# A change to a kernel

A Trainium2 kernel in Tile. Each change is traced through the code before it is run; then its result is given, and at the end why.

## The inputs

From the reference program:

~~~python
D_MODEL = 2048
BATCH = 1
SEQ = 256
DEPTH = 1
S5_WIDTH = D_MODEL // 2
S5_GROUP = 16
S5_GROUPS = S5_WIDTH // S5_GROUP
S5_STATE = 64
S5_DT_MIN = 0.001
S5_DT_MAX = 0.1
DN_HEADS = 8
DN_DK = 128
DN_DV = 128
DN_QK_WIDTH = DN_HEADS * DN_DK
DN_V_WIDTH = DN_HEADS * DN_DV
DN_CONV = 4
DN_CHUNK = 64
DN_DT_MIN = 0.001
DN_DT_MAX = 0.1
FFN_DIM = 5632
FFN_CONV = 3
NORM_EPS = 1e-6
OFF_U = S5_WIDTH
OFF_QKV = OFF_U + 2 * DN_QK_WIDTH + DN_V_WIDTH
OFF_Z = OFF_QKV + DN_V_WIDTH
OFF_BETA = OFF_Z + DN_HEADS
OFF_ALPHA = OFF_BETA + DN_HEADS
OFF_GS = OFF_ALPHA + D_MODEL
N_IN = OFF_GS + D_MODEL
SPLITS = [OFF_U, OFF_QKV, OFF_Z, OFF_BETA, OFF_ALPHA, OFF_GS]
GRID_W = 64
CTX_LEN = 256
D_MIX = D_MODEL
D_ATTN = D_MIX // 2
D_RWKV = D_MIX - D_ATTN
HEAD_DIM = 64
N_HEADS_A = D_ATTN // HEAD_DIM
N_KV_HEADS = 4
GQA_GROUP = N_HEADS_A // N_KV_HEADS
WINDOW = 128
BLOCK = 128
BAND = BLOCK + 2 * WINDOW
ROPE_BASE = 10000.0
RWKV_HEAD = 64
N_HEADS_R = D_RWKV // RWKV_HEAD
def setup_inputs(seed=0):
    out = dict(first_inputs(seed))
    for name, value in second_inputs(seed + 1).items():
        if name != "x":
            out[name + "_2"] = value
    return out
def setup_inputs(seed=0):
    import zlib
    import numpy as np
    out = dict(_drawn_inputs(seed))
    spreads = {}
    factors = {'mix_norm_w': 4.271,
     's5_log_dt': 38.352,
     's5_a_re': 64.0,
     's5_a_im': 38.128,
     's5_b_re': 52.584,
     's5_b_im': 54.912,
     's5_c_re': 53.32,
     's5_c_im': 53.736,
     'dn_norm_w': 8.0,
     'ffn_norm_w': 3.855,
     'final_norm_w': 2.742,
     'ada_b_2': 2.781,
     'norm1_g_2': 5.249,
     'norm2_g_2': 26.113,
     'attn_sink_2': 8.0,
     'w_up_2': 13.557,
     'k_k_2': 200.0,
     'k_a_2': 5.173,
     'lnx_g_2': 172.43,
     'lnx_b_2': 200.0,
     'w0_2': 3.664}
    for name, (base, spread) in spreads.items():
        noise = np.random.default_rng([zlib.crc32(name.encode()), seed]).standard_normal(out[name].shape)
        drawn = base * np.exp(spread * noise) if base else spread * noise
        out[name] = jnp.asarray(drawn.astype(out[name].dtype))
    for name, factor in factors.items():
        out[name] = (out[name] * factor).astype(out[name].dtype)
    return out
~~~

## The kernel

This version passes the check below. Parts that the changes do not touch are left out, as marked.

~~~python
import itertools
from contextlib import ExitStack
import numpy as np
import concourse.bass as bass
import concourse.tile as tile
from concourse import mybir
from concourse._compat import with_exitstack
F32 = mybir.dt.float32
F32R = mybir.dt.float32r
BF16 = mybir.dt.bfloat16
AF = mybir.ActivationFunctionType
ALU = mybir.AluOpType
# ... lines 13 to 42 left out
def _constants():
# ... lines 44 to 63 left out
    return np.concatenate([c[n].astype(np.float32) for n, _ in _CS], axis=1)
class Feat:
    def __init__(self, tiles):
        self.tiles = tiles
# ... lines 68 to 71 left out
class Kern:
# ... lines 73 to 78 left out
        self.ps = mk("ps", 1, space=PSUM)
        self.pd = mk("dr", 1, space=DRAM)
        self.n = 0
        self.ada = None
        self.N4, self.NQ, self.N2, self.NE, self.N1, self.NW, self.NWR, self.NWL = 20, 11, 8, 5, 5, 3, 2, 2
    def feat(self, n, name, dt=F32):
        return Feat([self.t4([128, 4, 256], dt, name=f"{name}{i}") for i in range(n // 4)])
# ... lines 86 to 91 left out
    def t4(self, shape, dt=F32, name="t4"):
        return self.pb.tile(shape, dt, tag="b4", name=name, bufs=self.N4)
    def tq(self, shape, dt=F32, name="tq"):
        return self.pb.tile(shape, dt, tag="q4", name=name, bufs=self.NQ)
    def t2(self, shape, dt=F32, name="t2"):
# ... lines 97 to 103 left out
    def pm(self, shape, name="pm"):
        return self.ps.tile(shape, F32, tag="m", name=name, bufs=4)
    def pacc(self, name="acc"):
        return self.ps.tile([128, 2, 256], F32, tag="acc", name=name, bufs=3)
# ... lines 108 to 115 left out
    def setup(self):
# ... lines 117 to 125 left out
        for nm, v in (("e6", EPS), ("e12", EPS * EPS), ("e6x128", 128 * EPS), ("lnx", 64e-5), ("hpi", float(np.pi / 2))):
            t = self.pc.tile([128, 1], F32, name="eps_" + nm)
            nc.vector.memset(t, v)
            self.eps[nm] = t
# ... lines 130 to 132 left out
        nc.scalar.activation(th, cc, AF.Tanh, scale=0.5)
# ... lines 134 to 139 left out
        self.ada = itertools.chain(self.ada_rows(16, 32, 1), self.ada_cols(), self.ada_rows(16, 32))
    def ada_tile(self, src):
        w = self.pw.tile([128, 512], F32, tag="wa", name="w_ada", bufs=3)
        self.nc.sync.dma_start(w, src)
        return w
    def ada_cols(self):
# ... lines 146 to 151 left out
        for i, (sb, kt, g) in enumerate(steps):
            if kt == g == 0:
                ps = self.ps.tile([128, 512], F32, tag="ada", name="ada_ps", bufs=1)
# ... lines 155 to 162 left out
            nc.scalar.copy(m.rearrange("p a b -> p (a b)"), ps)
# ... lines 164 to 174 left out
        self.ada = itertools.chain(self.ada_rows(32, 64), self.ada_rows(64, 80))
# ... lines 176 to 183 left out
                ps = self.ps.tile([128, 512], F32, tag="ada", name="ada_c", bufs=1)
# ... lines 185 to 204 left out
        self.ada = self.ada_rows(80, 96)
# ... lines 206 to 208 left out
    def wchunk(self, src, kb, w):
# ... lines 210 to 212 left out
        r = self.pw.tile([128, 2, 512], F32R, tag="wr", name="wr", bufs=self.NWR)
        l = self.pw.tile([128, 2, 512], F32R, tag="wl", name="wl", bufs=self.NWL)
        nc.scalar.copy(r[:, :kb, :w], t[:, :kb, :w])
# ... lines 216 to 252 left out
    def split(self, hh, ll, src):
        self.nc.scalar.copy(hh, src)
        self.nc.vector.tensor_tensor(ll, src, hh.bitcast(F32), ALU.subtract)
    def sumsq(self, x, scale=None, nk=16):
        nc = self.nc
        ps = self.pm([128, 256], name="ss")
        for kt in range(nk):
            sq = self.t1([128, 256], name="sq")
            if scale is None:
                nc.scalar.activation(sq, x(kt), AF.Square)
            else:
                nc.scalar.activation(sq, x(kt), AF.Square, scale=scale(kt))
# ... lines 265 to 268 left out
        nc.scalar.copy(part, ps)
# ... lines 270 to 272 left out
    def rsqrt(self, ps, scale, bias, name="rs", out=None):
        nc = self.nc
        s = self.t1([128, 256], name="sqrt")
        nc.scalar.activation(s, ps, AF.Sqrt, scale=scale, bias=bias)
# ... lines 277 to 279 left out
    def h_alloc(self, nm, n=16):
        return self.feat(n, nm + "h", F32R), self.feat(n, nm + "l", F32R)
# ... lines 282 to 291 left out
    def qkv(self):
        nc = self.nc
        self.KQ = [self.t4([128, 2, 2, 256], name=f"KQ{i}") for i in range(4)]
# ... lines 295 to 297 left out
        def evac_at(blk):
            def evac(i, ps):
                j0 = blk * 4 + i * 2
                t = self.te([128, 2, 256], name="conv")
                for j in range(2):
                    jj = j0 + j
                    nc.scalar.activation(t[:, j], ps[:, j], AF.Copy, scale=cw[:, 72 + jj:73 + jj])
# ... lines 305 to 309 left out
                nc.scalar.activation(th, t, AF.Tanh)
# ... lines 311 to 322 left out
    def inv_norms(self, sqs, N, kind, bias, scale=1.0, floor=None, s=None, ps=None):
# ... lines 324 to 326 left out
        rows = slice(0, 32 * min(n, 4))
        ps = self.pm([128, N], name="ns") if ps is None else ps
# ... lines 329 to 332 left out
        if floor is not None:
            src = self.t2([128, N], name="nsf")
            nc.vector.tensor_scalar(src, ps, floor, None, ALU.max)
        if s is None:
            s = self.t2([128, N], name="nsq")
        if callable(bias):
            bias(s, src)
        else:
            nc.scalar.activation(s[rows], src[rows], AF.Sqrt, scale=scale, bias=bias if bias == 0.0 else bias[rows])
# ... lines 342 to 350 left out
    def l2(self, half):
        nc = self.nc
        KQ = lambda h: self.KQ[half * 2 + h // 2][:, h % 2]
        def sq(h):
            def f():
                t = self.t2([128, 512], name="l2sq")
# ... lines 357 to 359 left out
        def root(s, src):
            nc.scalar.activation(s[:, :256], src[:, :256], AF.Sqrt, bias=self.eps["e6"])
            nc.scalar.activation(s[:, 256:], src[:, 256:], AF.Sqrt, scale=128.0, bias=self.eps["e6x128"])
# ... lines 363 to 367 left out
    def beta_alpha(self):
        nc = self.nc
        slab, used = self.t4([128, 1024], name="dn_small"), [0]
# ... lines 371 to 379 left out
        self.dense(self.a["w_in"], 16, 5120, 16, self.hh, self.hl, lambda i, ps: nc.scalar.copy(ba, ps[:16, 0]))
        ps = self.pm([128, 4, 16], name="ba_t")
# ... lines 382 to 389 left out
        nc.scalar.activation(th, BA[:, :, 0:8], AF.Tanh, scale=0.5)
# ... lines 391 to 397 left out
        nc.scalar.activation(e, ab, AF.Exp, scale=-1.0)
# ... lines 399 to 430 left out
    def decay(self):
# ... lines 432 to 441 left out
        for i in range(2):
# ... lines 443 to 445 left out
            s8 = slice(i * 8, i * 8 + 8)
# ... lines 447 to 460 left out
        for h in range(2):
# ... lines 462 to 469 left out
            qe = self.t4([128, 4, 256], name="qe")
# ... lines 471 to 475 left out
    def inv(self, N):
# ... lines 477 to 479 left out
        L2 = self.t2([128, 16, 2, 16], name="invL2")
# ... lines 481 to 488 left out
        R = self.t1([128, 16, 16], name="invR")
        nc.gpsimd.memset(R, 0.0)
        nc.gpsimd.memset(R.rearrange("p s t -> p (s t)")[:, ::17], 1.0)
        tmp = self.t2([128, 512], name="invtmp")
# ... lines 493 to 511 left out
        for X, Z, nm in ((R.rearrange("p s t -> p t s"), L2, "invDT"), (R, tmp, "invD")):
            Z = Z if nm == "invDT" else tmp.rearrange("p (t b s) -> p t b s", t=16, b=2)
            nc.scalar.activation(Z[:, :, 0], X, AF.Copy, scale=b2[:, 0:1])
            v.tensor_scalar(Z[:, :, 1], X, b2[:, 1:2], None, ALU.mult)
            d = self.t2([128, 16, 32], name=nm)
# ... lines 517 to 520 left out
    def merge(self, N, dT, dN, alloc=None):
# ... lines 522 to 524 left out
        q32 = [slice(32 * q, 32 * q + 32) for q in range(4)]
# ... lines 526 to 535 left out
        b1 = self.t2([128, U, 32], name="invB1")
        nc.scalar.copy(b1, p1)
# ... lines 538 to 549 left out
        bt = self.t2([128, U, 32], name="invBT")
        nc.scalar.copy(bt[q32[1]], p4[q32[1]])
# ... lines 552 to 556 left out
        for q in range(4):
            o = 32 * (q % 2)
            nc.scalar.copy(DT[q32[q], :, o:o + 32], dT[q32[q]])
# ... lines 560 to 562 left out
    def deltanet(self):
# ... lines 564 to 569 left out
        for j in range(4):
            ps = self.pm([128, 4, 128], name="dn_sc")
            for c in range(4):
                cs = slice(c * 64, c * 64 + 64)
                for e in range(2):
                    kq = K(2 * j + e)
                    nc.tensor.matmul(ps[64 * e:64 * e + 64, c], lhsT=kq[:, 0, cs], rhs=kq[:, :, cs], start=True,
                                     stop=True)
            sj = slice(j * 4, j * 4 + 4)
# ... lines 579 to 583 left out
        for j in range(4):
            sj = slice(j * 4, j * 4 + 4)
# ... lines 586 to 595 left out
        S = self.tq([128, 8, 128], name="dn_S")
        oT = [self.tq([128, 4, 256], name=f"dn_o{i}") for i in range(2)]
        for c in range(4):
            cs = slice(c * 64, c * 64 + 64)
            if c == 0:
                X = lambda j: VB[j // 2][:, j % 2 * 4]
            else:
                p1 = self.pm([128, 4, 128], name="dn_p1")
                Xt = self.t2([128, 4, 128], name="dn_X")
                for j in range(4):
                    for e in range(2):
                        nc.tensor.matmul(p1[64 * e:64 * e + 64, j], lhsT=K(2 * j + e)[:, 0, cs], rhs=S[:, 2 * j + e],
# ... lines 608 to 613 left out
            po = [self.pm([128, 4, 64], name="dn_po") for _ in range(2)] if c else [None, None]
            if c:
                for e in range(2):
                    for j in range(4):
                        nc.tensor.matmul(po[e][:, j], lhsT=S[:, 2 * j + e], rhs=self.qe[e][:, j, cs], start=j == 0,
                                         stop=False)
            p2 = self.pm([128, 4, 128], name="dn_p2")
            for j in range(4):
                for e in range(2):
                    h = slice(64 * e, 64 * e + 64)
                    nc.tensor.matmul(p2[h, j], lhsT=DT[h, j * 4 + c], rhs=X(j)[h], start=True, stop=True)
            vn = self.t2([128, 4, 128], name="dn_vn")
            nc.scalar.copy(vn, p2)
            if c < 3:
                for e in range(2):
                    h = slice(64 * e, 64 * e + 64)
                    Se = S.rearrange("p (j e) v -> p e j v", e=2)[:, e]
# ... lines 631 to 640 left out
            for e in range(2):
                h = slice(64 * e, 64 * e + 64)
# ... lines 643 to 646 left out
                nc.scalar.copy(oT[e][:, :, cs], po[e])
        self.oT = oT
    def z_gate(self):
        nc = self.nc
        self.zT = self.feat(8, "dn_z")
        def evac_at(blk):
            def evac(i, ps):
                th = self.te([128, 2, 256], name="zth")
                nc.scalar.activation(th, ps, AF.Tanh, scale=0.5)
# ... lines 656 to 680 left out
    def u_proj(self):
        nc = self.nc
        self.uT = self.feat(8, "s5_u")
        for blk in range(2):
            def evac(i, ps, blk=blk):
                j = blk * 4 + i * 2
                nc.scalar.copy(self.uT.pair(j), ps)
            self.dense(self.a["w_in"], 16, blk * 512, 512, self.hh, self.hl, evac)
    def expm1(self, x):
# ... lines 690 to 699 left out
        cs = [1.0 / f for f in (5040.0, 720.0, 120.0, 24.0, 6.0, 2.0)]
        v.tensor_scalar(p, r, cs[0], cs[1], ALU.mult, ALU.add)
        for c in cs[2:]:
# ... lines 703 to 718 left out
    def s5_setup(self):
# ... lines 720 to 744 left out
        nc.scalar.activation(sh, red, AF.Sin, scale=0.5)
        nc.scalar.activation(ab, red, AF.Abs)
        nc.scalar.activation(ch, ab, AF.Sin, scale=-0.5, bias=self.eps["hpi"])
# ... lines 748 to 773 left out
        bk = lambda ap: ap.unsqueeze(2).to_broadcast([128, 32, 32])
        v.tensor_tensor(tm, cT[1], bk(ki), ALU.mult)
        v.tensor_tensor(CP[0], cT[0], bk(kr), ALU.mult)
        v.tensor_tensor(CP[1], tm, CP[0], ALU.subtract)
        v.tensor_tensor(CP[0], CP[0], tm, ALU.subtract)
        v.tensor_tensor(tm, cT[1], bk(kr), ALU.mult)
        v.tensor_tensor(CN, cT[0], bk(ki), ALU.mult)
        v.scalar_tensor_tensor(CN, CN, -1.0, tm, ALU.mult, ALU.subtract)
        self.CP, self.CN = CP, CN
        ph, pl = t("ph"), t("pl")
        v.tensor_scalar(ph, phi, 384.0, None, ALU.add)
        v.tensor_scalar(ph, ph, 384.0, None, ALU.subtract)
        v.tensor_tensor(pl, phi, ph, ALU.subtract)
# ... lines 787 to 789 left out
        r = self.t2([128, 32, 16], name="s5_r")
        for w, mul in ((0, 16.0), (1, 1.0)):
# ... lines 792 to 796 left out
            v.scalar_tensor_tensor(r, io, mul, bt(pl), ALU.mult, ALU.mult)
            v.tensor_tensor(f, f, r, ALU.add)
    def s5(self):
# ... lines 800 to 805 left out
        for i8 in range(8):
            py = self.pm([128, 256], name="s5_py")
            bT = self.pb.tile([128, 2, 128], F32, tag="w_up", name="s5_b", bufs=1)
            nc.sync.dma_start(bT, self.a["s5_bT"][:, :, i8])
            for q0 in (0, 2):
                i = i8 * 4 + q0
                f = self.t2([128, 2, 16, 16], name="s5_f")
                r = self.t2([128, 2, 16, 16], name="s5_r")
# ... lines 814 to 819 left out
                nc.scalar.activation(ts_, ts_, AF.Sin, scale=PI2)
                nc.scalar.activation(tc_, tc_, AF.Sin, scale=-PI2, bias=self.eps["hpi"])
                rows = [slice(32 * (q0 + e), 32 * (q0 + e) + 32) for e in range(2)]
                pws = [self.pm([128, 2, 256], name="s5_pw") for _ in range(2)]
# ... lines 824 to 827 left out
                for e in range(2):
# ... lines 829 to 836 left out
                    V = self.t2([128, 2, 256], name="s5_v")
# ... lines 838 to 855 left out
    def dn_proj(self):
        nc = self.nc
        self.mdn = self.feat(16, "mdn")
        for blk in range(4):
            ths = []
            def ev_g(i, ps):
                th = self.te([128, 2, 256], name="gdth")
                nc.scalar.activation(th, ps, AF.Tanh, scale=0.5)
# ... lines 864 to 870 left out
    def gs_gate(self):
        nc = self.nc
        self.gs = self.feat(16, "gs")
        for blk in range(4):
            def ev(i, ps, blk=blk):
                j = blk * 4 + i * 2
                nc.scalar.activation(self.gs.pair(j), ps, AF.Tanh, scale=0.5)
            self.dense(self.a["w_in"], 16, 5136 + blk * 512, 512, self.hh, self.hl, ev)
    def glu(self):
# ... lines 880 to 882 left out
        for blk in range(4):
            ths = []
            def ev_b(i, ps):
                th = self.te([128, 2, 256], name="glth")
                nc.scalar.activation(th, ps, AF.Tanh, scale=0.5)
                ths.append(th)
            def ev_a(i, ps, blk=blk):
# ... lines 890 to 894 left out
                for k in range(2):
                    nc.scalar.activation(mh(j + k), t[:, k], AF.Copy, scale=0.5)
# ... lines 897 to 925 left out
    def ffn(self, up_blocks, down, acc, acc_last=None, before_last=None):
        nsl = FF // 512
        cur = None
        for s in range(nsl + 1):
            val, nxt = up_blocks(s) if s < nsl else None, None
            if val is not None and (cur is None or s == nsl - 1):
                nxt = tuple(self.t4([128, 4, 256], F32R, name=f"hid{i}") for i in range(2))
# ... lines 933 to 935 left out
            if cur is not None:
                ph, pl = cur
                for blk in range(4):
# ... lines 939 to 944 left out
                    self.dense(down, 4, blk * 512, 512, lambda k: ph[:, k], lambda k: pl[:, k], ev, r0=(s - 1) * 4)
            if val is not None and nxt is None:
                nxt = tuple(self.t4([128, 4, 256], F32R, name=f"hid{i}") for i in range(2))
# ... lines 948 to 951 left out
    def ffn1(self):
# ... lines 953 to 958 left out
        def up(s):
            acts = []
            def conv(i, ps, base):
                t = self.te([128, 2, 256], name="fconv")
                for j in range(2):
                    jj = base + s * 4 + i * 2 + j
                    w = lambda k: cw[:, k * 88 + jj:k * 88 + jj + 1]
                    nc.scalar.activation(t[:, j], ps[:, j], AF.Copy, scale=w(2))
# ... lines 967 to 970 left out
            def ev_a(i, ps):
                t = conv(i, ps, 0)
                h = self.te([128, 2, 256], name="fth")
                nc.scalar.activation(h, t, AF.Tanh)
# ... lines 975 to 982 left out
                                             lambda i, ps: ev_v(i, ps, th, tl))
        def acc(s, j, ps):
            d = self.x1.pair(j)
            v.tensor_tensor(d, d, ps, ALU.add)
        self.ffn(up, self.a["ffn_down"], acc)
    def mid_norms(self):
        nc = self.nc
        v = nc.vector
        x = self.x1
        fw = self.P("final_norm_w")
        ss = self.pm([128, 2, 256], name="ss")
        for kt in range(16):
            sq = self.t1([128, 256], name="sq")
            nc.scalar.activation(sq, x(kt), AF.Square)
            g = kt % 4
            o = ss[32 * g:32 * g + 32]
            nc.tensor.matmul(o[:, 0], lhsT=self.w2e[:, kt:kt + 1].to_broadcast([128, 32]), rhs=sq, start=kt < 4,
                             stop=False)
            nc.tensor.matmul(o[:, 1], lhsT=self.ones[:, 0:32], rhs=sq, start=False, stop=kt >= 12)
        r = []
        for i in range(2):
            part = self.t1([128, 256], name="sspart")
            nc.scalar.copy(part, ss[:, i])
            tot = self.pm([128, 256], name="sstot")
            nc.tensor.matmul(tot, lhsT=self.ones, rhs=part, start=True, stop=True)
            if i == 0:
                r = self.rsqrt(tot, 1.0 / (32 * D), self.eps["e12"])
            else:
                self.s1 = part
                nc.scalar.copy(part, tot)
        hh, hl = self.h_alloc("h")
        self.norm_split(x, lambda kt: self.gfw[:, kt:kt + 1], lambda kt: self.mod[:, 0, kt:kt + 1], r, hh, hl)
        self.hh, self.hl = hh, hl
    def x2_spill(self):
        nc = self.nc
        x = self.x1
        fw = self.P("final_norm_w")
        r = self.rsqrt(self.s1, 1.0 / (32 * D), self.eps["e6"])
        self.x2d = self.pd.tile([D, T], F32, name="x2d")
        xd = self.x2d.rearrange("(k p) t -> p k t", p=128)
        for i, t in enumerate(x.tiles):
            for k in range(4):
                kt = i * 4 + k
                nc.vector.scalar_tensor_tensor(x(kt), x(kt), fw[:, kt:kt + 1], r, ALU.mult, ALU.mult)
            nc.sync.dma_start(xd[:, i * 4:i * 4 + 4], t)
    def mod1(self):
        self.gs1 = self.tiny([128, 2, 16], name="gs1")
        for w in range(2):
            self.nc.vector.scalar_tensor_tensor(self.gs1[:, w], self.mod[:, w, 16:32], 1.0, self.P("norm1_g"), ALU.add,
                                                ALU.mult)
        fw = self.P("final_norm_w")
        self.gfw, self.w2e = self.tiny([128, 16], name="gfw"), self.tiny([128, 16], name="w2e")
        self.nc.vector.tensor_tensor(self.gfw, self.gs1[:, 0], fw, ALU.mult)
        self.nc.vector.tensor_tensor(self.w2e, fw, fw, ALU.mult)
        self.nc.vector.tensor_scalar(self.w2e, self.w2e, EPS, None, ALU.add)
    def ctx_norm(self):
        nc = self.nc
        x = self.feat_load(16, "ctx_in", self.a["ctxT"])
        return self.norm_x(x, lambda kt: self.gs1[:, 1, kt:kt + 1],
                           lambda kt: self.mod[:, 1, kt:kt + 1])
    def rw_setup(self):
        nc = self.nc
        v = nc.vector
        mp, mn = self.P("ts_prev"), self.P("ts_next")
        self.tsc = self.tiny([128, 32], name="ts_c0")[:, :29]
        v.scalar_tensor_tensor(self.tsc, mp, -1.0, mn, ALU.mult, ALU.subtract)
        v.tensor_scalar(self.tsc, self.tsc, 1.0, None, ALU.add)
        self.w0h = self.tiny([128, 16], name="w0h")
        self.a0h = self.tiny([128, 16], name="a0h")
        v.tensor_scalar(self.w0h, self.P("w0"), 0.5, None, ALU.mult)
        v.tensor_scalar(self.a0h, self.P("a0"), 0.5, None, ALU.mult)
        self.ka = self.tiny([128, 2, 8], name="ka")
        v.tensor_scalar(self.ka[:, 0], self.P("k_a"), 0.5, None, ALU.mult)
        v.tensor_scalar(self.ka[:, 1], self.P("k_a"), -0.5, 1.0, ALU.mult, ALU.add)
    def shift(self, dst, ps, j, m=128):
        nc = self.nc
        op, on = PV["ts_prev"][0] + j, PV["ts_next"][0] + j
        nc.scalar.activation(dst, ps, AF.Copy, scale=self.tsc[:m, j:j + 1])
        nc.vector.scalar_tensor_tensor(dst[:, 1:], ps[:, :255], self.pv[:m, op:op + 1], dst[:, 1:], ALU.mult, ALU.add)
        nc.vector.scalar_tensor_tensor(dst[:, :255], ps[:, 1:], self.pv[:m, on:on + 1], dst[:, :255], ALU.mult,
# ... lines 1063 to 1078 stand in the diff
        for ch, c0, j0 in (("k", 2560, 8), ("v", 3584, 16), ("r", 1536, 0)):
            if ch in what:
                if half == 0:
                    R[ch] = Feat([])
                R[ch].tiles.append(self.t4([128, 4, 256], name=f"{nm}{ch}{half}"))
                def ev(i, ps, t=R[ch], j0=j0):
                    for j in range(2):
                        f = half * 4 + i * 2 + j
                        self.shift(t(f), ps[:, j], j0 + f)
                self.dense(self.a["w_in2"], 16, c0 + half * 512, 512, h[0], h[1], ev)
        if "k" in what:
            self.rw_kk(R, half)
    def rw_gate(self, R, h):
        nc = self.nc
        g = self.t2([128, 2, 256], name="rw_g")
        def ev(i, ps):
            m = (128, 32)[i]
            self.shift(g[:m, i], ps[:m, 0], 26 + i, m)
            nc.scalar.activation(g[:m, i], g[:m, i], AF.Tanh, scale=0.5)
            nc.vector.tensor_scalar(g[:m, i], g[:m, i], 0.5, 0.5, ALU.mult, ALU.add)
        self.dense(self.a["w_in2"], 16, 4864, 160, h[0], h[1], ev)
        R["g"] = g
    def rw_kk(self, R, half):
        nc = self.nc
        def sq(j):
            def f():
                t = self.t1([128, 256], name="sq")
                nc.scalar.activation(t, R["k"](j), AF.Square, scale=self.P("k_k", j))
                return t
            return f
        s = self.pb.tile([128, 256], F32, tag="nsq", name="rw_nsq", bufs=2)
        R["kkn"][half] = self.inv_norms([sq(half * 4 + j) for j in range(4)], 256, "64", 0.0, floor=1e-12, s=s)
    def rw_front(self, R, hp, up, na, el, N, al):
        nc = self.nc
        v = nc.vector
        f5 = float(np.exp(-0.5))
        c3 = lambda ap: ap.rearrange("p (c t) -> p c t", c=4)
        d8 = lambda ap: ap.rearrange("p d (c t) -> p (d c) t", c=4)
        hs = (slice(0, 64), slice(64, 128))
        cols = slice(hp % 2 * 128, hp % 2 * 128 + 128)
        k_, lo = R["k"](hp), R["lo"]
        rev = lambda ap, d: ap if d == 0 else ap[:, ::-1]
        pk = self.pm([128, 256], name="rw_pk")
        R["kkn"][hp // 4](hp % 4, pk)
# ... lines 1123 to 1134 stand in the diff
        for d in range(2):
            v.tensor_tensor_scan(cum[:, d], self.C("reset"), th[:, d], 0.0, ALU.mult, ALU.add)
        E = th
        nc.scalar.activation(E, cum, AF.Exp, scale=-f5)
        Ei = cum
        nc.scalar.activation(Ei, cum, AF.Exp, scale=f5)
        v.tensor_copy(el[:, hp % 2], E.rearrange("p d (c t) -> p d c t", c=4)[:, :, :, 63])
        kd = self.t2([128, 2, 256], name="rw_kd")
        v.tensor_scalar(kd, ta, self.ka[:, 0, hp:hp + 1], self.ka[:, 1, hp:hp + 1], ALU.mult, ALU.add)
        v.tensor_scalar(ta, ta, 0.5, 0.5, ALU.mult, ALU.add)
        for d in range(2):
            v.tensor_tensor(kd[:, d], kd[:, d], rev(k_, d), ALU.mult)
            v.tensor_tensor(ta[:, d], ta[:, d], rev(kk, d), ALU.mult)
        BK = al("BK")([128, 8, 2, 64], name="rw_BK")
        for e, h in enumerate(hs):
# ... lines 1150 to 1160 stand in the diff
        if na == 2:
            bon = self.t1([128, 256], name="rw_bon")
            v.tensor_tensor(bon, kd[:, 0], kd[:, 1, ::-1], ALU.add)
            v.scalar_tensor_tensor(bon, bon, self.P("r_k", hp), R["r"](hp), ALU.mult, ALU.mult)
        yield
        M1 = al("M")([128, 2, 2, 4, 64], name="rw_M1") if na == 2 else None
# ... lines 1167 to 1176 stand in the diff
                    v.tensor_tensor(M1[:, e, d] if a else N[e][:, hp % 2, d], pss[e][:, :, a], mask[a], ALU.mult)
            pt = self.pm([128, 4, 128], name="rw_pt")
            for c in range(4):
                nc.tensor.transpose(pt[:, c], bk(d, c), self.C("ident"))
            nc.scalar.copy(BKT[:, d], pt)
        yield AR, M1, BKT, bon
    def rw_quad(self, R, hq, S, first, out, b4=()):
        nc = self.nc
        v = nc.vector
        h0, h1 = slice(0, 64), slice(64, 128)
        hs = (h0, h1)
        na = 2 if out else 1
        al = lambda n: self.t4 if n in b4 else self.tq
        up = []
        for n in ("w_up", "a_up"):
            t = self.pb.tile([128, 256], F32, tag=n, name=n, bufs=1)
            nc.sync.dma_start(t, self.a[n][:, hq * 256:hq * 256 + 256])
            up.append(t)
        el = self.tiny([128, 2, 2, 4], name="rw_el", bufs=3)
        N = [al("N")([128, 2, 2, 4, 64], name=f"rw_N{e}") for e in range(2)]
        fr = [self.rw_front(R, 2 * hq + i, up, na, el, N, al) for i in range(2)]
        for f in fr:
            next(f)
        yield
        fr = [next(f) for f in fr]
        yield
        ARs, Ms, BKTs, bons = zip(*fr)
        Nu = [n.rearrange("p a d c t -> p (a d c) t") for n in N]
        dT, dN = self.inv(lambda h: Nu[h][hs[h]])
        SAV = [al("SAV")([128, 2, 2, 2, 2, 64], name=f"rw_SAV{i}") for i in range(2)]
        vp = R["v"].pair(2 * hq)
        vr = self.t2([128, 2, 256], name="rw_vr")
        nc.scalar.copy(vr, vp[:, :, ::-1])
        idn = self.C("ident")
        for i in range(2):
            pv = self.pm([128, 2, 2, 2, 64], name="rw_pv")
            for p in range(2):
                for d in range(2):
                    nc.tensor.transpose(pv[:, p, d].rearrange("t e f -> t (e f)"), (vp, vr)[d][:, p, i * 128:i * 128 + 128],
                                        idn)
            for c in range(2):
                for e in range(2):
                    nc.scalar.copy(SAV[i][hs[1 - e], c, :, :, e], pv[hs[c], :, :, e])
        sav = lambda c, p, d, e, r=slice(0, 128): SAV[c // 2][r, c % 2, p, d, e]
        if out:
            for p in range(2):
                pb = self.pm([128, 256], name="rw_pb")
                nc.tensor.matmul(pb, lhsT=self.C("bones"), rhs=bons[p], start=True, stop=True)
                v.tensor_tensor(vp[:, p], pb, vp[:, p], ALU.mult)
        P2 = self.pb.tile([128, 2, 2, 4, 64], F32, tag="p2", name="rw_P2", bufs=1)
        for p in range(2):
            p2 = self.pm([128, 2, 4, 64], name="rw_p2")
            for d in range(2):
                for c in range(4):
                    for e in range(2):
                        o = hs[1 - e]
                        nc.tensor.matmul(p2[hs[e], d, c], lhsT=N[e][o, p, d, c], rhs=sav(c, p, d, e, o), start=True,
                                         stop=True)
            nc.scalar.copy(P2[:, p], p2)
        yield
        DT = self.merge(lambda a, b, u, t0, t1: Nu[a // 64][a:b, u, t0:t1], dT, dN, al("DT"))
        pde = [(p, d, e) for p in range(2) for d in range(2) for e in range(2)]
        yield
        for c in range(4):
            if c:
                yield
            zero = first and c == 0
            cs = slice(c * 64, c * 64 + 64)
            if zero:
                X = P2[:, :, :, 0]
# ... lines 1247 to 1253 stand in the diff
            if out:
                py = self.pm([128, 2, 2, 64], name="rw_py")
                for p, d, e in pde:
                    nc.tensor.matmul(py[hs[e], p, d], lhsT=S[hs[e], p, d], rhs=ARs[p][hs[e], d, 1, cs],
                                     start=p == d == 0, stop=False)
            pa = self.pm([128, 2, 2, 64], name="rw_pa")
            for p, d, e in pde:
                nc.tensor.matmul(pa[hs[e], p, d], lhsT=DT[hs[e], p * 8 + d * 4 + c], rhs=X[hs[e], p, d], start=True,
                                 stop=True)
            nc.scalar.copy(SAV[c // 2][h0, c % 2, :, :, 0], pa[h0])
            v.tensor_copy(SAV[c // 2][h1, c % 2, :, :, 1], pa[h1])
            if not out or c < 3:
                pS = self.pm([128, 2, 2, 64], name="rw_pS")
                for p, d, e in pde:
                    nc.tensor.matmul(pS[hs[e], p, d], lhsT=BKTs[p][:, d, c, e * 64:e * 64 + 64], rhs=sav(c, p, d, e),
                                     start=True, stop=True)
                elc = el[:, :, :, c:c + 1].to_broadcast([128, 2, 2, 64])
                if zero:
                    v.tensor_tensor(S, pS, elc, ALU.mult)
                else:
                    v.tensor_tensor(S, S, pS, ALU.add)
                    v.tensor_tensor(S, S, elc, ALU.mult)
            if out:
                for p, d, e in pde:
                    nc.tensor.matmul(py[hs[e], p, d], lhsT=sav(c, p, d, e), rhs=Ms[p][:, e, d, c], start=False,
                                     stop=p == d == 1)
                y = R["r"].pair(2 * hq)
                yf, yb = y[:, :, cs], y[:, :, (3 - c) * 64:(4 - c) * 64][:, :, ::-1]
                if c < 2:
                    nc.scalar.copy(yf, py[:, :, 0])
                    nc.scalar.copy(yb, py[:, :, 1])
                else:
                    v.tensor_tensor(yf, yf, py[:, :, 0], ALU.add)
                    v.tensor_tensor(yb, yb, py[:, :, 1], ALU.add)
    def ctx_cols(self, h):
        nc = self.nc
        self.ckd = self.pd.tile([512, T], F32, name="ckv")
        def ev(i, ps):
            t = self.te([128, 2, 256], name="ctx_kv")
            nc.scalar.copy(t, ps)
            nc.sync.dma_start(self.ckd.rearrange("(j p) t -> p j t", p=128)[:, 2 * i:2 * i + 2], t)
        self.dense(self.a["w_in2"], 16, 1024, 512, h[0], h[1], ev)
    def ctx_path(self):
        h = self.ctx_norm()
        self.Sst = self.t4([128, 8, 2, 64], name="rw_S")
        self.cR = R = {"kkn": [None, None]}
        self.rw_lora(R, h, "c")
        for half in range(2):
            self.rw_cols(R, h, "kv", "c", half)
        self.ctx_cols(h)
    def ctx_quads(self):
        qs = [self.rw_quad(self.cR, hq, self.Sst[:, 2 * hq:2 * hq + 2], True, False) for hq in range(4)]
        self.pipeline(qs)
    def early(self, qs):
        next(qs[0])
        for q, n in zip(qs, qs[1:] + [None]):
            for _ in range(2):
                next(q)
            if n is not None:
                next(n)
            self.run(q)
    def run(self, g):
        for _ in g:
            pass
    def pipeline(self, qs):
        for i, q in enumerate(qs):
            for _ in range(4):
                if i:
                    next(qs[i - 1], None)
                next(q)
        for _ in qs[-1]:
            pass
    def rw_x(self, half):
        h = (self.hh, self.hl)
        if half == 0:
            self.rwR = {"kkn": [None, None]}
            self.rw_cols(self.rwR, h, "k", "x", 0)
            self.x2_spill()
            self.rw_lora(self.rwR, h, "x")
        self.rw_cols(self.rwR, h, "kvr"[1 - half:], "x", half)
# ... lines 1334 to 1337 left out
    def rw_out_gate(self):
        nc = self.nc
        g = self.rwR["g"]
        gu = [self.t4([128, 1024], name=f"g_up{i}") for i in range(2)]
# ... lines 1342 to 1344 left out
        for j in range(0, 8, 2):
            pg = self.pacc(name="rw_pg")
            for i in range(2):
                cols = slice((j + i) * 128, (j + i) * 128 + 128)
                nc.tensor.matmul(pg[:, i], lhsT=gu[0][:, cols], rhs=g[:, 0], start=i == 0, stop=False)
                nc.tensor.matmul(pg[:, i], lhsT=gu[1][:32, cols], rhs=g[:32, 1], start=False, stop=i == 1)
            nc.scalar.copy(self.rwG.pair(j), pg)
# ... lines 1352 to 1377 left out
    def attn_cols(self):
        nc = self.nc
        v = nc.vector
        rp = self.t4([128, 1024], name="rope")
# ... lines 1382 to 1388 left out
        def rope(dst, ps, scale):
            raw = self.te([128, 2, 256], name="rope_raw")
            nc.scalar.activation(raw, ps, AF.Copy, scale=scale)
# ... lines 1392 to 1404 left out
        def ev(i, ps):
            if i == 0:
                rope(kv[0], ps, 1.0)
            else:
                nc.scalar.copy(kv[1], ps)
        self.dense(W, 16, 1024, 512, self.hh, self.hl, ev)
        self.kd = [self.t4([128, 2, 2, 256], name=f"kd{f}") for f in range(2)]
        self.vt = self.t4([128, 4, 4, 64], name="vt")
# ... lines 1413 to 1415 left out
        for s, (k, vv) in enumerate(((kv[0], kv[1]), (ck, cv))):
            for f in range(2):
                hf = slice(64 * f, 64 * f + 64)
                for o in (slice(0, 64), slice(64, 128)):
                    nc.sync.dma_start(self.kd[f][o][:, :, s], k[hf, 0:2])
            for tt in range(2):
# ... lines 1422 to 1424 left out
                nc.scalar.copy(self.vt[:, s * 2 + tt].rearrange("p a v -> p (a v)"), pv.rearrange("p f v -> p (f v)"))
    def attention(self):
# ... lines 1427 to 1432 left out
        hf = (slice(0, 64), slice(64, 128))
        idn = self.C("ident")
        for kvh in range(4):
            k2 = self.kd[kvh % 2][:, kvh // 2]
            KS = self.t4([128, 2, 2, 256], F32R, name="at_ks")
            self.split(KS[:, 0], KS[:, 1], k2)
            q2 = self.qT.pair(kvh * 2)
            QS = self.t4([128, 2, 2, 256], F32R, name="at_qs")
            for e in range(2):
                nc.scalar.copy(QS[hf[e], :, e], q2[hf[e]])
            for e in range(2):
                v.tensor_tensor(QS[hf[1 - e], :, e], q2[hf[e]], QS[hf[e], :, e].bitcast(F32), ALU.subtract)
            for qb in range(2):
                pob = self.ps.tile([128, 2, 256], F32, tag="ada", name="at_po", bufs=1)
                po, rb = (pob[:, i].rearrange("p (f t) -> p f t", f=2) for i in range(2))
                qs = slice(qb * 128, qb * 128 + 128)
                i0 = (kvh * 2 + qb) * 4
                m0 = 128 - 128 * qb
                for f in range(2):
                    j = kvh * 2 + f
                    ps = [self.pacc(name="at_ps").rearrange("p a t -> p (a t)") for _ in range(2)]
# ... lines 1454 to 1466 left out
                    for e in range(2):
# ... lines 1468 to 1473 left out
                        (nc.scalar.copy if e else v.tensor_copy)(PT, pt)
# ... lines 1475 to 1479 left out
                i4 = slice(i0, i0 + 4)
# ... lines 1481 to 1487 left out
                nc.scalar.copy(rs, rt)
# ... lines 1489 to 1492 left out
                nc.scalar.copy(rc, rb)
# ... lines 1494 to 1510 left out
    def ffn2(self):
# ... lines 1512 to 1517 left out
        def up(s):
            acts = []
            def ev_a(i, ps):
                h = self.te([128, 2, 256], name="fth")
                nc.scalar.activation(h, ps, AF.Tanh, scale=0.5)
# ... lines 1523 to 1532 left out
        def acc(s, j, ps):
            o = y.pair(j)
            if s == 0:
                nc.scalar.copy(o, ps)
# ... lines 1537 to 1545 left out
        self.ffn(up, self.a["w2"], acc, acc_last, before_last)
# ... lines 1547 to 1557 left out
    def program(self, out):
# ... lines 1559 to 1590 left out
        self.early([self.rw_xq(1, ()), self.rw_xq(2, ('AR',)), self.rw_xq(3, ('AR',))])
# ... lines 1592 to 1647 left out
def _layout(inputs):
    g = lambda n: np.asarray(inputs[n])
    cols = []
    for n, w in _PV:
        if n in _PV_REPLICATED:
            cols.append(_replicated(g(_PV_REPLICATED[n])))
        elif n == "s5_log_dt":
            cols.append(_feature_major(np.repeat(g(n).reshape(-1), 64), w))
        else:
            cols.append(_feature_major(g(_PV_FROM.get(n, n)), w))
    a = {"pv": np.concatenate(cols, axis=1), "cst": _constants(), "rope": _rope()}
# ... lines 1659 to 1683 left out
~~~

## The check

Each version is built for the chip and then run in the instruction-level simulator with its race detector on. The run must end, and the outputs must be finite and agree with the reference within bounds. A version can fail by a data race, a semaphore race, a deadlock, NaN or inf, wrong values, a read of memory that it has not written, or a refusal by the build. The simulator fills memory that was never written with NaN and refuses most reads of bytes that still belong to an earlier tile. Tile gives a tile its slot at its first write; tiles of one tag take their slots in the order in which the code first writes them, while other ready work may be reordered; a deadlock over slots is found when the kernel is built. The race detector takes semaphore waits and drains, with what follows from them, as order. Queue order serves between TensorE's matmuls and transposes, except in the row-tile case below; on another engine it does not order a compute instruction's write after an earlier compute instruction's read, whatever the distance. It also counts as data races, when nothing orders them, two engines on one PSUM bank and 32-partition quadrant, reads included; two matmuls from different row tiles of one tiling mode into one bank and quadrant; and two Pool instructions in which different Q7 cores both read or both write the same 16 partitions, the cores being counted from each operand's start partition. A wait on an engine's compute instruction covers its earlier compute instructions. Most reads of SBUF or PSUM bytes last written under another tensor's name are refused, padding included.

## Change 1, to the kernel above

~~~diff
--- before.py
+++ after.py
@@ -1063,16 +1063,12 @@
                                        ALU.add)
     def rw_lora(self, R, h, nm):
         nc = self.nc
-        lo = self.t4([128, 2, 2, 256], name=nm + "lora")
-        nc.gpsimd.memset(lo[0:64, :, 1], 0.0)
-        nc.gpsimd.memset(lo[64:128, :, 0], 0.0)
+        lo = self.t4([128, 2, 256], name=nm + "lora")
         def ev(i, ps):
             for l in range(2):
                 t = self.t1([128, 256], name="lo_raw")
                 self.shift(t, ps[:, l], 24 + l)
-                for d in range(2):
-                    hd = slice(64 * d, 64 * d + 64)
-                    nc.scalar.activation(lo[hd, l, d], t[hd], AF.Copy if l else AF.Tanh)
+                nc.scalar.activation(lo[:, l], t, AF.Copy if l else AF.Tanh)
         self.dense(self.a["w_in2"], 16, 4608, 256, h[0], h[1], ev)
         R["lo"] = lo
     def rw_cols(self, R, h, what, nm, half):
@@ -1123,12 +1119,13 @@
         kk = self.t1([128, 256], name="rw_kk")
         v.scalar_tensor_tensor(kk, k_, self.P("k_k", hp), pk, ALU.mult, ALU.mult)
         th, ta = self.t2([128, 2, 256], name="rw_th"), self.t2([128, 2, 256], name="rw_ta")
+        pl = [self.pm([128, 2, 256], name="rw_pl") for _ in range(2)]
+        for l in range(2):
+            for d in range(2):
+                nc.tensor.matmul(pl[d][:, l], lhsT=up[l][hs[d], cols], rhs=lo[hs[d], l], start=True, stop=True)
         for x, l, bias in ((th, 0, self.w0h), (ta, 1, self.a0h)):
-            pl = self.pm([128, 2, 256], name="rw_pl")
-            nc.tensor.matmul(pl.rearrange("p d t -> p (d t)"), lhsT=up[l][:, cols],
-                             rhs=lo[:, l].rearrange("p d t -> p (d t)"), start=True, stop=True)
             for d in range(2):
-                nc.scalar.activation(rev(x[:, d], d), pl[:, d], AF.Tanh, scale=0.5,
+                nc.scalar.activation(rev(x[:, d], d), pl[d][:, l], AF.Tanh, scale=0.5,
                                      bias=bias[:, d * 8 + hp:d * 8 + hp + 1])
         v.tensor_scalar(th, th, 0.5, 0.5, ALU.mult, ALU.add)
         cum = self.t2([128, 2, 256], name="rw_cum")
@@ -1150,11 +1147,18 @@
             v.scalar_tensor_tensor(BK[h, :, e], d8(Ei[h]), -1.0, d8(ta[h]), ALU.mult, ALU.mult)
             v.tensor_tensor(BK[h, :, 1 - e], d8(kd[h]), d8(Ei[h]), ALU.mult)
         bk = lambda d, c: BK[:, d * 4 + c].rearrange("p a t -> p (a t)")
-        AR = (al("AR") if na == 2 else self.t2)([128, 2, na, 256], name="rw_AR")
+        if na == 2:
+            AR = al("AR")([128, 2, na, 256], name="rw_AR")
+        else:
+            AR = al("AR")([128, 2, 4, 2, 64], name="rw_AR")
+            for e in range(2):
+                nc.gpsimd.memset(AR[hs[1 - e], :, :, e], 0.0)
         for d in range(2):
-            a3, k3, e3 = c3(AR[:, d, 0]), c3(rev(kk, d)), c3(E[:, d])
-            v.tensor_tensor(a3[:, :, 1:], k3[:, :, 1:], e3[:, :, :63], ALU.mult)
-            nc.scalar.copy(a3[:, :, 0:1], k3[:, :, 0:1])
+            k3, e3 = c3(rev(kk, d)), c3(E[:, d])
+            for h, a3 in (((slice(0, 128), c3(AR[:, d, 0])),) if na == 2 else
+                          [(hs[e], AR[:, d, :, e]) for e in range(2)]):
+                v.tensor_tensor(a3[h, :, 1:], k3[h, :, 1:], e3[h, :, :63], ALU.mult)
+                nc.scalar.copy(a3[h, :, 0:1], k3[h, :, 0:1])
             if na == 2:
                 v.tensor_tensor(AR[:, d, 1], rev(R["r"](hp), d), E[:, d], ALU.mult)
         bon = None
@@ -1167,10 +1171,17 @@
         mask = [self.C("mrwkv")[:, a * 64:a * 64 + 64].unsqueeze(1).to_broadcast([128, 4, 64]) for a in range(na)]
         BKT = al("BKT")([128, 2, 4, 128], name="rw_BKT")
         for d in range(2):
-            pss = [self.pm([128, 4, na, 64], name="rw_ps") for _ in range(2)]
+            if na == 2:
+                pss = [self.pm([128, 4, na, 64], name="rw_ps") for _ in range(2)]
+            else:
+                ps = self.pm([128, 4, 2, 64], name="rw_ps")
+                pss = [ps[:, :, e:e + 1] for e in range(2)]
             for c in range(4):
                 cs = slice(c * 64, c * 64 + 64)
-                for e in range(2):
+                if na == 1:
+                    nc.tensor.matmul(ps[:, c].rearrange("p e t -> p (e t)"), lhsT=bk(d, c),
+                                     rhs=AR[:, d, c].rearrange("p e t -> p (e t)"), start=True, stop=True)
+                for e in range(2 if na == 2 else 0):
                     nc.tensor.matmul(pss[e][:, c], lhsT=bk(d, c)[hs[e]], rhs=AR[hs[e], d, :, cs], start=True, stop=True)
             for e in range(2):
                 for a in range(na):
@@ -1247,7 +1258,8 @@
             else:
                 px = self.pm([128, 2, 2, 64], name="rw_px")
                 for p, d, e in pde:
-                    nc.tensor.matmul(px[hs[e], p, d], lhsT=ARs[p][hs[e], d, 0, cs], rhs=S[hs[e], p, d], start=True,
+                    a = ARs[p][hs[e], d, 0, cs] if out else ARs[p][hs[e], d, c, e]
+                    nc.tensor.matmul(px[hs[e], p, d], lhsT=a, rhs=S[hs[e], p, d], start=True,
                                      stop=True)
                 X = self.t1([128, 2, 2, 64], name="rw_X")
                 v.tensor_tensor(X, px, P2[:, :, :, c], ALU.add)
~~~

### Trace

1. The hunks in order.
   - `rw_lora`: `lo` (tag b4) shrinks from [128,2,2,256] to [128,2,256]. Two Pool memsets go, and one activation per `l` writes `lo[:, l]`.
   - `rw_front`, low-rank part: two PSUM tiles `pl[0]`, `pl[1]` (tag m, 4 slots), filled by four K=64 matmuls. Four activations read `pl[d][:, l]`.
   - `rw_front`, AR: for na == 1, AR goes from `self.t2` [128,2,1,256] to `al("AR")` [128,2,4,2,64] (4 KiB). Two Pool memsets are added, plus writes split by `e`.
   - Phase 2: for na == 1, one `ps` [128,4,2,64] per `d` and K=128 matmuls.
   - `rw_quad`: px takes `ARs[p][hs[e], d, c, e]` when not `out`.

2. Does `lo` keep its meaning? The old form held direction d in partitions 64d..64d+63 and zeros elsewhere, so `up[l][:, cols]` contributed only rows 64d..64d+63. The new product `up[l][hs[d], cols]` with `lo[hs[d], l]` sums those same rows. `nc.scalar.activation(lo[:, l], t, ...)` writes all 128 partitions for l=0 and l=1 before they are read. The removed zeros are read by no printed line.

3. Do the four matmuls collide? Their order is pl[0][:,0] from rows 0-63, pl[1][:,0] from rows 64-127, pl[0][:,1], pl[1][:,1]. Each tile is 2*256*4 = 2048 bytes, one bank, and each bank sees a single row tile. The second start in pl[0] clears written-bits over the bank but not data (the Trainium skill, PSUM page), and nothing accumulates afterwards. The ScalarE reads come after both writes of the bank in the code, and Tile orders same-bank pairs of two engines. M=128 fills every partition read. With pk, three m tiles are open at once, which is within four.

4. Is the padded AR right? `AR[hs[1 - e], :, :, e]` is zeroed: e=0 zeroes partitions 64-127 and e=1 zeroes 0-63, so the two memsets fall on different Q7 cores. The other halves come from `a3[h, :, 1:]` and `a3[h, :, 0:1]` with h=hs[e]. For d=0,1 and all four c, every byte has a writer. The K=128 product for column block e then sums only hs[e] rows, equal to the old K=64 product. `pss[e][:, :, a]` with a=0 is [128,4,64], which matches the mask. `ps` is 4*2*64*4 = 2048 bytes, one bank. The new px operand is the same 64 columns of chunk c. Values hold.

5. Which slots does AR now take? `ctx_quads` calls `self.rw_quad(self.cR, hq, ..., True, False)` with b4 = (), so `al = lambda n: self.t4 if n in b4 else self.tq` gives `tq`: tag q4, `bufs=self.NQ`, and NQ = 11. The context quads therefore take two q4 tiles more each. Can 11 slots still hold the overlap that `pipeline` makes?

6. Yields of `rw_quad`: y1 after front phase 1 (BK, AR written), y2 after phase 2 (N, BKT), y3 after SAV and P2, y4 after merge (DT), then one per chunk. For i=0, q0 runs to y4. For i=1 the code order is q0 chunk 0, q1 phase 1, q0 chunk 1, q1 phase 2, q0 chunk 2, q1 SAV, q0 chunk 3, q1 merge.
   As a baseline, the old counts at q1's SAV: q0 keeps BKT 2, DT 1 and, with SAV[0] free after chunk 1, SAV 1, so 4; q1 has N 2, BKT 2, SAV 2, so 6. The total is 10. At phase 2 the old peak was 4 + BK 2 + N 2 + BKT 1 = 9. Both fit in 11.

7. The new counts, at q1's phase 2, after q0's chunk 1.
   - q0: AR 2 (read by px in chunks 2 and 3), BKT 2 (read by pS through chunk 3, as `not out` holds), SAV[1] 1, DT 1. That is 6.
   - q1: BK 2 and AR 2, both written in phase 1 and read in phase 2. That is 4.
   - Sum 10. The first write of N[0] (`e`=0, d=0) takes slot 11. The first write of N[1] (`e`=1, d=0) needs a twelfth.
   The allocation inside `merge` is left out. If its DT were not in q4, N[1] would take slot 11, and BKT of the first front would need a twelfth while its BK is still read for d=1.

8. Could a slot free itself? q1's BK and AR of the first front are read by that front's d=1 matmuls. Its AR is read again in q1's own chunks 1 to 3, so it stays. BK[0] could be freed after its d=1 matmul and transpose, which write only PSUM. Are they blocked by N[1]? Tag m in code order for phase 2 of the first front is ps(d0), pt(d0), ps(d1), pt(d1): exactly four tiles. They need no q4 slot, so all four may run, after which BK[0] has no further reader and is released. Step 7's "needs a twelfth" is therefore not final: N[1] can take BK[0]'s slot, at 11 live.

9. Continue from there. ps(d0) is drained into N[0] and N[1] and leaves its bank. Next in q4 order is BKT of the first front, written by `nc.scalar.copy(BKT[:, d], pt)`. Live tiles are q0's 6, BK[1], AR 2 and N 2, which is 11. BKT[0] needs a twelfth. Who can give one?
   - BK[1] is read by the second front's d=0 and d=1 matmuls and transposes, needing tag m tiles ps, pt, ps, pt. Both ps tiles of the first front drain into N, so two banks free up. pt(d0) and pt(d1) stay, as their copies need BKT[0]. The second front's ps(d0) and pt(d0) take the two free banks. ps(d0) drains into N[:, 1], already allocated, so its bank passes to ps(d1), which drains too, and pt(d1) takes the last bank. BK[1] has then been read fully and frees its slot: BKT[0] fits at 11.
   - BKT[1] then needs a twelfth: q0's 6, AR 2, N 2, BKT[0] 1 = 11.

10. Who can release a slot for BKT[1]? q1's AR, N and BKT[0] are needed later in q1. q0's six go only with chunks 2 and 3. After BKT[0] is written, its two pt banks are free, and the second front's two pt tiles hold the other two banks. q0's chunk 2 follows in code order: px, pa, pS of tag m may use the two free banks in turn, each drained into X, SAV[1] or S. Chunk 2 thus runs, but it frees none of AR, BKT, SAV[1], DT, since chunk 3 reads all four kinds.

11. Can chunk 3 run early? Between chunk 2 and chunk 3 stands q1's y2-to-y3 part. It writes two `rw_pv` and two `rw_p2` tag m tiles before q0's chunk 3 px. `rw_pv` drains only into SAV: `nc.scalar.copy(SAV[i][hs[1 - e], c, ...], pv[...])`. SAV is q4, written first after BKT[1], which waits. Two second-front pt banks plus two `rw_pv` banks make four, all waiting on q4. `rw_p2` and chunk 3's px come later in tag order, so they get no bank. q0's slots need chunk 3; chunk 3 needs a bank; the banks need q4 slots. The cycle is closed.

12. Does this depend on DT? Without it in q4, BKT[1] fits at 11, but SAV[0] then needs a twelfth (q0's 5, AR 2, N 2, BKT 2 = 11). Both `rw_pv` and both `rw_p2` tiles can then fill the four banks: `rw_pv` cannot drain, and `rw_p2` reads SAV through `sav`, so chunk 3's px waits just the same.

13. Weighing: values, initialization and bank use close. The fault is AR's move from `t2` to `tq`, which puts the q4 demand at 12 or more during the first overlap of context quads, with the only releases behind tag m tiles that wait on those slots. It is met when the build allocates slots, before any simulation. The remaining doubt is in the left-out lines, such as a changed NQ. The forecast is a slot deadlock found by the build.

Verdict before the run: it deadlocks (chance of passing: 6 in 100).

### Result

The version deadlocked.

~~~text
DeadlockException: Deadlock detected!
Tile w_up_13157 (needed by I-13158, InstDMACopy from kernel.py::1204) is waiting for a slot of tag 'w_up' (without tag= or offset=, a tile's tag is its name) of pool 'b' (bufs=1); all of that tag's slots are held by w_up_12575.
Tile a_up_13159 (needed by I-13160, InstDMACopy from kernel.py::1204) is waiting for a slot of tag 'a_up' (without tag= or offset=, a tile's tag is its name) of pool 'b' (bufs=1); all of that tag's slots are held by a_up_12577.
Tile rw_BKT_12152 (needed by I-12165, InstTensorCopy from kernel.py::1192) is waiting for a slot of tag 'q4' of pool 'b' (bufs=11); all of that tag's slots are held by invDT64_11760, rw_AR_11552, rw_AR_11598, rw_AR_12035, rw_AR_12081, rw_BKT_11609, rw_BKT_11636, rw_BKT_12125, rw_N0_11998, rw_N1_11999, rw_SAV1_11702.
Tile ada_c_23497 (needed by I-23498, InstMatmult from kernel.py::187) is waiting for a slot of tag 'ada' of pool 'ps' (bufs=1); all of that tag's slots are held by ada_c_22306.
Tile wr_23121 (needed by I-23123, InstTensorCopy from kernel.py::215) is waiting for a slot of tag 'wr' (without tag= or offset=, a tile's tag is its name) of pool 'w' (bufs=2); all of that tag's slots are held by wr_23058, wr_23091.
Tile w_ada_23242 (needed by I-23243, InstDMACopy from kernel.py::143) is waiting for a slot of tag 'wa' of pool 'w' (bufs=3); all of that tag's slots are held by w_ada_22868, w_ada_23086, w_ada_23149.
Tile w_23212 (needed by I-23213, InstDMACopy from kernel.py::212) is waiting for a slot of tag 'w' (without tag= or offset=, a tile's tag is its name) of pool 'w' (bufs=3); all of that tag's slots are held by w_23119, w_23152, w_23182.
If the tiles on a line above must be live at the same time, raise bufs= for their tag or give some of them another tag.
  line 1692, in kernel: with tile.TileContext(nc, schedule_with_timeline_sim=True) as tc:
~~~

## Trying a fix

Steps 9 and 10 found this. The waiting rw_BKT_12152 is BKT[1]; the 11 q4 holders are q0's two AR, two BKT, SAV1 and invDT64, plus q1's two AR, N0, N1 and BKT[0]. Padded AR must end with phase 2; px needs only a compact copy.

~~~diff
--- before.py
+++ after.py
@@ -1148,16 +1148,16 @@
             v.tensor_tensor(BK[h, :, 1 - e], d8(kd[h]), d8(Ei[h]), ALU.mult)
         bk = lambda d, c: BK[:, d * 4 + c].rearrange("p a t -> p (a t)")
-        if na == 2:
-            AR = al("AR")([128, 2, na, 256], name="rw_AR")
-        else:
-            AR = al("AR")([128, 2, 4, 2, 64], name="rw_AR")
+        AR = (al("AR") if na == 2 else self.t2)([128, 2, na, 256], name="rw_AR")
+        if na == 1:
+            AZ = al("AR")([128, 2, 4, 2, 64], name="rw_AZ")
             for e in range(2):
-                nc.gpsimd.memset(AR[hs[1 - e], :, :, e], 0.0)
+                nc.gpsimd.memset(AZ[hs[1 - e], :, :, e], 0.0)
         for d in range(2):
-            k3, e3 = c3(rev(kk, d)), c3(E[:, d])
-            for h, a3 in (((slice(0, 128), c3(AR[:, d, 0])),) if na == 2 else
-                          [(hs[e], AR[:, d, :, e]) for e in range(2)]):
-                v.tensor_tensor(a3[h, :, 1:], k3[h, :, 1:], e3[h, :, :63], ALU.mult)
-                nc.scalar.copy(a3[h, :, 0:1], k3[h, :, 0:1])
+            a3, k3, e3 = c3(AR[:, d, 0]), c3(rev(kk, d)), c3(E[:, d])
+            v.tensor_tensor(a3[:, :, 1:], k3[:, :, 1:], e3[:, :, :63], ALU.mult)
+            nc.scalar.copy(a3[:, :, 0:1], k3[:, :, 0:1])
+            if na == 1:
+                for e in range(2):
+                    nc.scalar.copy(AZ[hs[e], d, :, e], a3[hs[e]])
             if na == 2:
                 v.tensor_tensor(AR[:, d, 1], rev(R["r"](hp), d), E[:, d], ALU.mult)
@@ -1181,5 +1181,5 @@
                 if na == 1:
                     nc.tensor.matmul(ps[:, c].rearrange("p e t -> p (e t)"), lhsT=bk(d, c),
-                                     rhs=AR[:, d, c].rearrange("p e t -> p (e t)"), start=True, stop=True)
+                                     rhs=AZ[:, d, c].rearrange("p e t -> p (e t)"), start=True, stop=True)
                 for e in range(2 if na == 2 else 0):
                     nc.tensor.matmul(pss[e][:, c], lhsT=bk(d, c)[hs[e]], rhs=AR[hs[e], d, :, cs], start=True, stop=True)
@@ -1259,6 +1259,5 @@
                 px = self.pm([128, 2, 2, 64], name="rw_px")
                 for p, d, e in pde:
-                    a = ARs[p][hs[e], d, 0, cs] if out else ARs[p][hs[e], d, c, e]
-                    nc.tensor.matmul(px[hs[e], p, d], lhsT=a, rhs=S[hs[e], p, d], start=True,
+                    nc.tensor.matmul(px[hs[e], p, d], lhsT=ARs[p][hs[e], d, 0, cs], rhs=S[hs[e], p, d], start=True,
                                      stop=True)
                 X = self.t1([128, 2, 2, 64], name="rw_X")
~~~

Compact AR returns to its former t2 slots. AZ dies with each front's phase-2 matmuls. At BKT[0], q4 holds q0's 4, BK 2, AZ 2, N 2 and BKT[0], 11 in all; BK[0] and AZ[0] then free before BKT[1]. The SAV peak returns to 10. Zeros and copies cover AZ completely. The zero-slack count and the two pl banks held together are the main risks, along with a fault in later x quads that the build had not reached. Chance of passing: 84 in 100.

The patched version passed the check.

The pass confirms that eleven `q4` slots suffice once the padded tile ends with phase 2. It does not prove that the padded tile "must end" there: another tag with room was not tried. The patch cures the slot shortage and keeps the K=128 products. It gives up the direct padded writes, adding a compact tile and four ScalarE copies per front. The patched version was not run on a chip.

## Why change 1 failed

The given rule decides: a tile gets its slot at its first write, and one tag's first writes keep code order. Before the change the tile that a context quad's `px` reads lay in `t2`, outside `q4`. The earlier quad's chunk 3 `px` comes, in tag `m`, after `rw_p2`, whose first matmul reads `SAV`, and `SAV` follows the waiting tile in `q4`. That link is read from the code and likely; no `m` waiter is listed.

On a chip. The build stops while the instructions are being ordered, so no program exists and nothing reaches a chip.

The trace in hindsight. Steps 7, 9 and 10 decided it. The result also settles the doubt of steps 7 and 12: DT sits in `q4`.

Step 4 is false in saying that the memsets "fall on different Q7 cores". Each operand spans 64 partitions, so counted from its start both use cores 0 to 3. They touch disjoint partitions, so no hazard follows.

Step 12 is false in saying that "both `rw_p2` tiles can then fill the four banks". Their first matmul reads `SAV`, which has no slot, so they take none; first-write order alone holds `px`.

The message does not show step 11's bank cycle.

To carry over. When a change moves a long-lived tile of a pipelined generator to another tag, count that tag's live tiles across both overlapping stages at each `yield`. Then check whether the releasing reads come later, in another tag's first-write order, than a tile that waits.
